# A change to a kernel

A Trainium2 kernel in Tile. Each change is traced through the code before it is run; then its result is given, and at the end why.

## The inputs

From the reference program:

~~~python
D_MODEL = 1024
BATCH = 1
SEQ = 2048
DEPTH = 1
DEC_BATCH = 8
DEC_SEQ = 4
PAST_LEN = 8192
PAGE_SIZE = 128
HEAD_DIM = 64
N_ATT_HEADS = 8
ATT_WIDTH = N_ATT_HEADS * HEAD_DIM
ATT_SCALE = HEAD_DIM ** -0.5
DILATED_GROUPS = ((128, 1), (512, 4), (2048, 16))
WINDOW_MAX = 2048
BAND_BLOCK = 128
ROPE_THETA = 10000.0
N_RET_HEADS = 4
RET_QK_DIM = 64
RET_V_DIM = 128
RET_QK_WIDTH = N_RET_HEADS * RET_QK_DIM
RET_V_WIDTH = N_RET_HEADS * RET_V_DIM
RET_CHUNK = 128
MIX_WIDTH = RET_V_WIDTH + ATT_WIDTH
IN_WIDTHS = (RET_QK_WIDTH, RET_QK_WIDTH, RET_V_WIDTH, RET_V_WIDTH, ATT_WIDTH, ATT_WIDTH, ATT_WIDTH)
IN_WIDTH = 2 * RET_QK_WIDTH + 2 * RET_V_WIDTH + 3 * ATT_WIDTH
D_FF = -(-8 * D_MODEL // (3 * 256)) * 256
N_MOD = 6
EPS = 1e-6
kernel_name = 'hymba_retention_dilated_attn_step'
_drawn_inputs = setup_inputs
def setup_inputs(seed: int = 0) -> dict:
    key = jax.random.key(seed)
    ks = jax.random.split(key, 18)
    buf = min(WINDOW_MAX, PAST_LEN)
    def nrm(k, shape, scale):
        return jax.random.normal(k, shape, jnp.float32) * scale
    return {
        'x_prompt': nrm(ks[0], (BATCH, SEQ, D_MODEL), 1.0),
        'x_sample': nrm(ks[1], (DEC_BATCH, DEC_SEQ, D_MODEL), 1.0),
        'cache_attn_k': nrm(ks[2], (DEPTH, DEC_BATCH, buf, N_ATT_HEADS, HEAD_DIM), 1.0),
        'cache_attn_v': nrm(ks[3], (DEPTH, DEC_BATCH, buf, N_ATT_HEADS, HEAD_DIM), 1.0),
        'state_ret': nrm(ks[4], (DEPTH, DEC_BATCH, N_RET_HEADS, RET_QK_DIM, RET_V_DIM), 1.0),
        'c_prompt': nrm(ks[5], (BATCH, D_MODEL), 1.0),
        'c_sample': nrm(ks[6], (DEC_BATCH, D_MODEL), 1.0),
        'w_ada': nrm(ks[7], (DEPTH, D_MODEL, N_MOD * D_MODEL), 0.5 * D_MODEL ** -0.5),
        'b_ada': nrm(ks[8], (DEPTH, N_MOD * D_MODEL), 0.02),
        'norm1_g': 1.0 + nrm(ks[9], (DEPTH, D_MODEL), 0.02),
        'w_in': nrm(ks[10], (DEPTH, D_MODEL, IN_WIDTH), D_MODEL ** -0.5),
        'w_out': nrm(ks[11], (DEPTH, MIX_WIDTH, D_MODEL), MIX_WIDTH ** -0.5),
        'norm2_g': 1.0 + nrm(ks[12], (DEPTH, D_MODEL), 0.02),
        'w_gate': nrm(ks[13], (DEPTH, D_MODEL, D_FF), D_MODEL ** -0.5),
        'w_up': nrm(ks[14], (DEPTH, D_MODEL, D_FF), D_MODEL ** -0.5),
        'w_down': nrm(ks[15], (DEPTH, D_FF, D_MODEL), D_FF ** -0.5),
        'final_g': 1.0 + nrm(ks[16], (D_MODEL,), 0.02),
    }
def setup_inputs(seed=0):
    import zlib
    import numpy as np
    out = dict(_drawn_inputs(seed))
    spreads = {}
    factors = {'cache_attn_k': 2.982, 'norm2_g': 8.0, 'final_g': 2.853}
    for name, (base, spread) in spreads.items():
        noise = np.random.default_rng([zlib.crc32(name.encode()), seed]).standard_normal(out[name].shape)
        drawn = base * np.exp(spread * noise) if base else spread * noise
        out[name] = jnp.asarray(drawn.astype(out[name].dtype))
    for name, factor in factors.items():
        out[name] = (out[name] * factor).astype(out[name].dtype)
    return out
~~~

## The kernel

This version passes the check below. Parts that the changes do not touch are left out, as marked.

~~~python
from contextlib import ExitStack
import concourse.bass as bass
import concourse.tile as tile
from concourse import mybir
from concourse._compat import with_exitstack
F32 = mybir.dt.float32
F32R = mybir.dt.float32r
AF = mybir.ActivationFunctionType
ALU = mybir.AluOpType
PSUM = bass.MemoryType.PSUM
DRAM = bass.MemoryType.DRAM
T, DM, NS, NB, NT4 = 2048, 1024, 32, 8, 4
HD, NAH, NRH, RV = 64, 8, 4, 128
DFF, NFF = 2816, 22
EPS = 1e-6
# ... lines 16 to 84 left out
def hybrid_step(ctx: ExitStack, tc: tile.TileContext, i: dict, o: dict):
    nc = tc.nc
    pe, act, dve, pool, sp = nc.tensor, nc.scalar, nc.vector, nc.gpsimd, nc.sync
    def f32(ap):
        return ap.bitcast(F32)
    def rr(ap):
        return ap.bitcast(F32R)
    def dma(dst, src, q=None):
# ... lines 93 to 106 left out
        def pools(name, bufs, space=None):
# ... lines 108 to 145 left out
    def rotate(dst, src, tab, kind, tmp_pool, np_, name):
        t1 = tmp_pool.tile([np_, 512], F32, tag="rt1", name="rt1")
        t2 = tmp_pool.tile([np_, 512], F32, tag="rt2", name="rt2")
# ... lines 149 to 176 left out
    def phase_in(after):
# ... lines 178 to 206 left out
        xts, xns, s3s = {}, {}, {}
# ... lines 208 to 246 left out
                    t = wraw.tile([128, 512], F32, tag="raw", name="raw")
# ... lines 248 to 294 left out
        B = {}
# ... lines 296 to 309 left out
        def rest_mm(x):
            n, q = divmod(x, 4)
            hi, lo = B.pop(("s", x))
            if q == 0:
                B["p"] = psz.tile([128, 512], F32, tag="z", name="adaps")
# ... lines 315 to 338 left out
        def sumsq(x, key, np_):
            s3 = s3s[key] = sm.tile([128, 3], F32, tag="s3", name="s3")[0:np_]
# ... lines 341 to 383 left out
        def xs_b():
# ... lines 385 to 391 left out
            for b in range(NB):
# ... lines 393 to 395 left out
                dve.tensor_tensor(tv[:, :, b], tv[:, :, b], b_, ALU.add)
            tf = t[:, 0:2, :].rearrange("p a n -> p (a n)").rearrange("p (k n) -> p k n", k=8)
            act.copy(hsT[:, :, 0:32], tf)
            dve.tensor_tensor(hsT[:, :, 32:64], tf, f32(hsT[:, :, 0:32]), ALU.subtract)
        def qk_out(t, which, z):
# ... lines 401 to 403 left out
            pool.tensor_tensor(lo, z, f32(hi), ALU.subtract)
# ... lines 405 to 421 left out
        def gemm(t, j, part=None, between=None):
# ... lines 423 to 428 left out
            elif t in EARLY:
# ... lines 430 to 440 left out
        def evac(t, c, ps):
# ... lines 442 to 449 left out
            elif c == 1:
# ... lines 451 to 453 left out
            elif c == 2:
# ... lines 455 to 457 left out
            elif c in (3, 4):
# ... lines 459 to 463 left out
            else:
# ... lines 465 to 470 left out
                pool.tensor_tensor(v[:, :, 0:64], zv, f32(v[:, :, 64:128]), ALU.subtract)
# ... lines 472 to 478 left out
        def sample_chunk(c, j):
# ... lines 480 to 485 left out
            s = zp.tile([128, 512], F32, tag="z", name="zs")[0:NS]
            act.copy(s, ps[32:64, :])
            dve.tensor_tensor(s, ps[0:32, :], s, ALU.add)
            if c in (0, 3, 4):
                rotate(s, s, rots[:, 1 if c else 0].rearrange("p (o a) v d -> p o a v d", o=1), max(0, c - 2), rp, NS, "s")
            elif c == 2:
# ... lines 492 to 519 left out
        at = {
            2: [(load_x, 1)],
            3: [(wl,)],
            4: [(norm_a, 0), (wl,), (load_bada, AO[3])],
            5: [(wl,)],
            6: [(norm_x, 0)],
# ... lines 526 to 533 left out
        for x in range(18):
# ... lines 535 to 540 left out
            n, q = divmod(x - 4 - ML, 4)
# ... lines 542 to 545 left out
            n, q = divmod(x - 3 - ML, 4)
            if 0 <= n < 4 and q == 0:
                ada_sum(n)
            for f, *a in at.get(x, ()):
# ... lines 550 to 570 left out
        for j, (hf, c) in enumerate(jobs):
            final = j == len(jobs) - 1
            late = j >= len(jobs) - 2
            if final:
                close_weights()
            elif late:
                close_early()
            for s in range(8):
                t = hf * 8 + s
                if late:
                    next(after)
# ... lines 582 to 585 left out
                m = {(0, 0): s + 2, (0, 4): s, (0, 5): s + 8}.get((hf, c))
                end = 8 if c == 0 else 16
                first = hf == 0 and c == 0
# ... lines 589 to 596 left out
                if first and s == 5:
                    load_xs()
                    sumsq(XS["x"], "s", NS)
# ... lines 600 to 609 left out
                if late:
                    next(after)
                if hf == 0 and 1 <= j <= 4:
# ... lines 613 to 618 left out
                elif j == 0 and s == 7:
# ... lines 620 to 632 left out
            if hf == 0:
# ... lines 634 to 637 left out
    def attention(after):
# ... lines 639 to 682 left out
        def row_max(h, gi):
# ... lines 684 to 687 left out
            for step, t0, prev, _, _, mc in groups[gi]:
# ... lines 689 to 698 left out
            for s, n, mc, off in todo:
                dve.tensor_tensor_reduce(out=junk[:, off - n:off], in0=s, in1=mask[:, 256 - n:256], scale=1.0, scalar=-3.0e38,
                                         op0=ALU.add, op1=ALU.max, accum_out=d["m"][:, mc:mc + 1])
# ... lines 702 to 716 left out
        def stats2(h):
# ... lines 718 to 723 left out
            dve.scalar_tensor_tensor(n[:, 1], r[:, 0], -1.0, f32(n[:, 0]), ALU.mult, ALU.subtract)
# ... lines 725 to 729 left out
        def weights(h, gi):
# ... lines 731 to 740 left out
            for x, (step, t0, _, nxt, kt, _) in enumerate(groups[gi]):
# ... lines 742 to 758 left out
            (dve if gi in DV[h] else pool).tensor_tensor(lo[:, 0:off], p[:, 0:off], f32(hi[:, 0:off]), ALU.subtract)
            return h, gi, hi, lo
        ACC = {}
        def values(h, gi, hi, lo):
# ... lines 763 to 770 left out
            for j, (step, t0, _, nxt, kt, _) in enumerate(groups[gi]):
                n = 256 if nxt else 128
                for e in range(n // 128):
                    q0 = t0 + 128 * step * e
                    cs = slice(off + 128 * e, off + 128 * e + 128)
                    if step == 16:
                        todo.append(("d", slice(128 * j, 128 * j + 128), step, kt, cs))
                    else:
                        todo.append((q0 // 512, q0 % 512 // (128 if step == 1 else 1), step, kt, cs))
                off += n
            for x, (b, oc, step, kt, cs) in enumerate(todo):
# ... lines 782 to 789 left out
                if step == 16:
                    o_ = ACC[b][:, oc]
                elif step == 4:
                    o_ = ACC[b][:, 128 * oc:128 * oc + 128]
                else:
                    o_ = ACC[b].rearrange("p (r w i) -> p w r i", r=4, w=4)[:, oc]
                ph, pl = hi[:, cs], lo[:, cs]
# ... lines 797 to 804 left out
            elif (gi - 4) % 4 == 3:
                s = slice(512 * bank, 512 * bank + 512)
                y = d["y"][:, s].rearrange("p (i r) -> p r i", r=4)
                dve.tensor_tensor(y, ACC.pop(bank)[0:66].rearrange("p (r i) -> p r i", r=4), y, ALU.add)
# ... lines 809 to 841 left out
        def ones(t):
            for x, v in ((3, 1.0), (2, 0.0)):
                dve.tensor_scalar(t[x][64:66], zero[64:66, 0:1].to_broadcast([2, T]), v, None, ALU.add)
# ... lines 845 to 862 left out
        def early(h):
            for x in range(10):
                row_max(h, 2 * x)
                row_max(h, 2 * x + 1)
                yield
            for f in (stats1, stats1w, None, stats1r, None, stats2, stats2w, None, stats2r):
                if f:
                    f(h)
                yield
        WAIT = 7
        C1 = 25
        for _ in range(WAIT):
            yield
        calls = WAIT
        for _ in early(0):
# ... lines 878 to 881 left out
            yield
        ahead = early(1)
        while calls < 32:
            calls += 1
            if calls >= C1:
                next(ahead)
            yield
# ... lines 889 to 903 left out
        for t in [v16] + v1s + v4s:
            pool.tensor_scalar(t[:, :, 128:130], zero[:, 0:32].rearrange("p (b d) -> p b d", d=2), 1.0, None, ALU.add)
# ... lines 906 to 913 left out
        for n in range(last + 8):
            tick()
            h, s = divmod(n, NG)
# ... lines 917 to 920 left out
            next(ahead, None)
# ... lines 922 to 949 left out
            if n == NAH * NG - 1:
                while closes:
                    closes.pop()()
                close_right()
                next(after)
            if n == last:
                close_left()
            if n >= NAH * NG:
                next(after)
        settle()
        close_low()
    def mixing(after, R):
# ... lines 962 to 975 left out
        S = {}
        def r0_(c):
            if c < 16:
                z = zin.tile([128, 1280], F32, tag="z", name="rz")
                kT = qkp.tile([128, 2, 128], F32, tag="kT", name="rkT")
                cs = slice(c * 128, c * 128 + 128)
                for e in range(2):
                    dma(qpad[c % 5][64 * e:64 * e + 64, e::2], d_rT[0:256, cs].rearrange("(k e d) n -> e d k n", e=2, d=64)[e])
                dma(kT, d_rT[256:512, cs].rearrange("(k p) n -> p k n", p=128))
                dma(z, d_r[cs, :])
# ... lines 986 to 998 left out
        def r3(c):
# ... lines 1000 to 1006 left out
            up = pR.tile([128, 2, 256], F32, tag="r", name="rup")
            for pr in range(2):
                pe.matmul(up[:, pr], d["kz"][:, pr * 128:(pr + 1) * 128], z[:, 256 + pr * 256:512 + pr * 256], start=(pr == 0),
# ... lines 1010 to 1014 left out
            pool.tensor_tensor(st4[:, 1], st4[:, 0], epx, ALU.add)
            pool.tensor_tensor(st4[:, 2], st4[:, 1], nhalf, ALU.pow)
            for h in range(4):
                pr, off = h // 2, 64 * (h % 2)
                r = rs[off:off + 64, pr, :]
                u = up[off:off + 64, pr, off * 2:off * 2 + 128]
                if c:
                    dve.scalar_tensor_tensor(r, r, _gpow(h, 128), u, ALU.mult, ALU.add)
# ... lines 1023 to 1035 left out
        def sa1():
# ... lines 1037 to 1043 left out
            for e in range(2):
                ps = slice(64 * e, 64 * e + 64)
                src = pt[ps, 0:128].rearrange("p (k b t) -> p k b t", k=4, t=4)
                hi, lo = (qb[ps].rearrange("p (k x) -> p k x", k=4)[:, :, 0:512].rearrange("p k (b y) -> p k b y", y=64)
                          [:, :, :, 32 * a + 4 * e:32 * a + 4 * e + 4] for a in range(2))
                act.copy(hi, src)
                todo.append((lo, src, hi))
            for lo, src, hi in todo:
                dve.tensor_tensor(lo, src, f32(hi), ALU.subtract)
# ... lines 1053 to 1084 left out
        def sr5():
# ... lines 1086 to 1089 left out
            pool.tensor_scalar(st4s[:, 1], st4s[:, 0], 1.0 / RV, EPS, ALU.mult, ALU.add)
# ... lines 1091 to 1098 left out
        def sr6():
# ... lines 1100 to 1104 left out
            dve.tensor_tensor(mixs[:, 0:4, 32:64], v, f32(mixs[:, 0:4, 0:32]), ALU.subtract)
# ... lines 1106 to 1110 left out
        def su(b):
# ... lines 1112 to 1116 left out
            for h in range(4):
                pr, off = h // 2, 64 * (h % 2)
                r = st0[off:off + 64, b, pr, :]
                dve.scalar_tensor_tensor(r, r, _gpow(h, 4), pu[off:off + 64, pr * 256 + 2 * off:pr * 256 + 2 * off + 128], ALU.mult,
                                         ALU.add)
# ... lines 1122 to 1124 left out
        raw, KT, VH, B = {}, {}, {}, {}
        def load_kv(which, x, t=None):
            if not 0 <= x < NP:
                return
            b, n = divmod(x, 7)
            if t is None:
                t = kvp.tile([128, 512], F32, tag=which, name=f"s{which}")
            raw[which, x] = t
# ... lines 1133 to 1137 left out
            if which == "v" and n == 0:
                vn = raw["n", b] = sw1.tile([4, 512], F32, tag="vn", name="vn")
                dma(vn, d_zs[4 * b:4 * b + 4, 2560:3072])
        def k_T(x):
            k = raw.pop(("k", x))
# ... lines 1143 to 1149 left out
            dve.tensor_tensor(kl, v, f32(kh), ALU.subtract)
            KT[x] = (kh, kl)
        def scores(x):
            b, n = divmod(x, 7)
            kh, kl = KT.pop(x)
            if n == 0:
                B[b] = dict(S=swk.tile([32, 900], F32, tag="S", name="sS"), m=sms.tile([32, 4], F32, tag="m", name="sm"))
            if n in (0, 4):
                B[b]["ps"] = pS.tile([128, 512], F32, tag="s", name="sps")
            d = B[b]
# ... lines 1160 to 1169 left out
            if n in (3, 6):
                hf = n // 4
                w = 388 if hf else 512
                S_ = d["S"][:, 512 * hf:512 * hf + w]
                dve.tensor_tensor(S_, ps[32:64, 0:w], smask[:, 512 * hf:512 * hf + w], ALU.add)
                dve.tensor_tensor_reduce(out=S_, in0=ps[0:32, 0:w], in1=S_, scale=1.0, scalar=-3.0e38, op0=ALU.add,
                                         op1=ALU.max, accum_out=d["m"][:, hf:hf + 1])
# ... lines 1177 to 1182 left out
        def weights_T(b):
            S_ = B[b]["S"]
# ... lines 1185 to 1188 left out
            PT = B[b]["PT"] = swk.tile([128, 8, 64], F32R, tag="PT", name="PT")
# ... lines 1190 to 1192 left out
            dve.tensor_tensor(PT[:, 0:7, 32:64], pv, f32(PT[:, 0:7, 0:32]), ALU.subtract)
            dve.tensor_tensor(PT[0:4, 7, 32:64], pt[0:4, 224:256], f32(PT[0:4, 7, 0:32]), ALU.subtract)
        def v_split(x):
            b, n = divmod(x, 7)
            v = raw.pop(("v", x))
# ... lines 1198 to 1200 left out
            pool.tensor_tensor(vl, v, f32(vh), ALU.subtract)
            VH[x] = (vh, vl)
            if n == 0:
                vn = raw.pop(("n", b))
# ... lines 1205 to 1207 left out
                pool.tensor_tensor(vnl, vn, f32(vnh), ALU.subtract)
                VH["n", b] = (vnh, vnl)
        def values(x):
            b, n = divmod(x, 7)
            d = B[b]
# ... lines 1213 to 1217 left out
            if n == 6:
# ... lines 1219 to 1222 left out
                dve.tensor_tensor(t, po[0:32], t, ALU.add)
                dve.scalar_tensor_tensor(t, t, d["m"][:, 3:4], sblk, ALU.mult, ALU.mult)
        def gather(b):
            t = B.pop(b)["t"]
# ... lines 1227 to 1231 left out
            dve.tensor_tensor(mixs[:, 4:8, 32 + 4 * b:36 + 4 * b], v, f32(mixs[:, 4:8, 4 * b:4 * b + 4]), ALU.subtract)
# ... lines 1233 to 1253 left out
        yield
# ... lines 1255 to 1259 left out
        def ret(t):
            k, p = divmod(t, 2)
# ... lines 1262 to 1287 left out
        zs = tre.tile([NS, 2560], F32, name="zs")
        pool.memset(qz, 0.0)
        pool.memset(qd, 0.0)
        for t in range(RPRE):
# ... lines 1292 to 1298 left out
            yield
# ... lines 1300 to 1303 left out
        for s in range(-RLEAD, NP + VL + 2 + VD):
# ... lines 1305 to 1344 left out
            b, n = divmod(s - 7 - KL, 7)
# ... lines 1346 to 1349 left out
            b, n = divmod(s - VL - 8 - VD, 7)
# ... lines 1351 to 1356 left out
            if s < 0:
                yield
# ... lines 1359 to 1364 left out
            if s >= S_OUT and (s < NP + KL or (s - NP - KL) % 2 == 0):
                next(after)
# ... lines 1367 to 1369 left out
    def phase_out(R, ff):
# ... lines 1371 to 1376 left out
        smo = P("osm", 4)
# ... lines 1378 to 1381 left out
        w = [wp.tile([128, 8, DM], F32R, name=f"wo{a}") for a in range(2)]
        g1 = one.tile([128, DM], F32, name="g1b")
# ... lines 1384 to 1394 left out
        def split(x):
            if x < len(halves):
# ... lines 1397 to 1406 left out
                eng.tensor_tensor(lo, m, f32(hi), ALU.subtract)
                load(x + 3)
        def load_x(t):
            x = Xs[t] = xp.tile([128, DM], F32, tag="x", name="ox")
            dma(x, i["x_prompt"][0, t * 128:(t + 1) * 128, :])
        RAW = {}
        def w_load(k):
            t = RAW[k] = (xp, x1p, xnp)[k % 3].tile([128, DM], F32, tag=("x", "x1", "xn")[k % 3], name="wor")
            dma(t, i["w_out"][0, k * 128:(k + 1) * 128, :])
        def w_split(k):
            t = RAW.pop(k)
            act.copy(w[0][:, k], t)
            dve.tensor_tensor(w[1][:, k], t, f32(w[0][:, k]), ALU.subtract)
        w_load(0)
        w_load(1)
        yield
        for k in range(8):
# ... lines 1424 to 1426 left out
            elif k == 6:
                load(0)
                load(1)
                dma(g1, d_g[0:1, 0, :].to_broadcast([128, DM]))
# ... lines 1431 to 1433 left out
            yield
        def stage1(t):
            pss = PSS[t] = [R["a"].tile([128, 512], F32, tag="a", name="oz") for _ in range(2)]
            for g in range(2):
                hi, lo = L.pop((t, g))
                for c in range(2):
                    cs = slice(c * 512, c * 512 + 512)
                    for k in range(4):
                        wh, wl = (a[:, 4 * g + k, cs] for a in w)
# ... lines 1443 to 1445 left out
                    yield
        def stage1e(t):
            pss = PSS.pop(t)
            x = Xs.pop(t)
            x1 = x1p.tile([128, DM], F32, tag="x1", name="x1")
            s3 = smo.tile([128, 4], F32, tag="s3", name="os3")
            xn = Xn[t] = xnp.tile([128, DM], F32, tag="xn", name="oxn")
            for c, ps in enumerate(pss):
                cs = slice(c * 512, c * 512 + 512)
                dve.tensor_tensor(x1[:, cs], ps, g1[:, cs], ALU.mult)
                dve.tensor_tensor(x1[:, cs], x1[:, cs], x[:, cs], ALU.add)
                act.activation(xn[:, cs], x1[:, cs], AF.Square, accum_out=s3[:, c:c + 1])
            later(d_x1[t * 128:(t + 1) * 128, :], x1)
            pool.tensor_tensor(s3[:, 0:1], s3[:, 0:1], s3[:, 1:2], ALU.add)
            pool.tensor_scalar(s3[:, 2:3], s3[:, 0:1], 1.0 / DM, EPS, ALU.mult, ALU.add)
            pool.tensor_tensor(s3[:, 3:4], s3[:, 2:3], nhalf[:, 0:1], ALU.pow)
            dve.tensor_scalar(xn, x1, s3[:, 3:4], None, ALU.mult)
        def stage2(t):
            xn = Xn.pop(t)
            h = h_p.tile([128, 8, 128], F32, tag="h", name="oh")
            for g in range(2):
# ... lines 1467 to 1469 left out
                for k in range(4):
# ... lines 1471 to 1474 left out
                    else:
                        dve.tensor_scalar(h[:, kk], v, modA[1][:, kk, 0:1], modB[1][:, kk, 0:1], ALU.mult, ALU.add)
            p = (t + 2) // 6
            j, q = divmod(t - TP[p], NT[p])
# ... lines 1479 to 1484 left out
        def put_out():
            for a in OUT:
                dma(*a)
            OUT.clear()
        def combine(b11, b21, b12, b22, t1, t2, t4):
            dve.tensor_tensor(t1, b12, b11, ALU.subtract)
            dve.tensor_tensor(t2, b22, t1, ALU.subtract)
            dve.tensor_tensor(b12, b22, b12, ALU.subtract)
            dve.tensor_tensor(t4, b21, t2, ALU.subtract)
# ... lines 1494 to 1500 stand in the diff
                act.copy(hi, src[x])
                pool.tensor_tensor(lo, src[x], f32(hi), ALU.subtract)
            def stage(x, dst):
                put(x, dst)
                for a in range(2):
                    OUT.append((d_B[p][a][:, x, :, qs], dst[a]))
            def out(x, dst):
                if p == 0 and x < 6:
                    put(x, [a[:, :, qs] for a in R["B"][x]])
# ... lines 1510 to 1523 stand in the diff
        def sample1():
            SM["ps"] = []
            for c in range(2):
                cs = slice(c * 512, c * 512 + 512)
                ps = R["b"].tile([128, 512], F32, tag="b", name="ozs")
                SM["ps"].append(ps)
                for a in range(2):
# ... lines 1531 to 1541 stand in the diff
                dve.tensor_tensor(x, x, t, ALU.add)
                act.activation(t, x, AF.Square, accum_out=s3[:, c:c + 1])
            later(d_x1s, SM["xs"])
            pool.tensor_tensor(s3[:, 2:3], s3[:, 0:1], s3[:, 1:2], ALU.add)
            pool.tensor_scalar(s3[:, 3:4], s3[:, 2:3], 1.0 / DM, EPS, ALU.mult, ALU.add)
            pool.tensor_tensor(s3[:, 4:5], s3[:, 3:4], nhalf[0:NS, 0:1], ALU.pow)
        def sample1x():
            dve.tensor_scalar(SM["g"], SM["xs"], SM["s3"][:, 4:5], None, ALU.mult)
        def sample2():
            xn = SM["g"]
            pt = R["b"].tile([128, 512], F32, tag="b", name="oTs")
# ... lines 1553 to 1559 stand in the diff
                dve.tensor_tensor(tv[:, :, b], v[:, :, b], modA[1][:, :, 1 + b:2 + b].to_broadcast([128, 8, 4]), ALU.mult)
# ... lines 1561 to 1567 stand in the diff
            for a, b in enumerate((hi, lo)):
                OUT.append((d_B[2][a].rearrange("p x k n -> p (x k) n")[:, :, 384:400], b.rearrange("p x k n -> p (x k) n")))
        for x in range(R["idle"]):
            yield
        P, close_a = group("right")
        R["a"] = P("opz", 4, PSUM)
        split(0)
        split(1)
        yield
        for x, _ in enumerate(stage1(order[0])):
            if x < 2:
                split(2 + x)
            yield
        stage1e(order[0])
        load_x(order[1])
        st = stage1(order[1])
        for x in range(3):
            next(st)
            if x < 2:
                split(4 + x)
            yield
        next(st)
# ... lines 1590 to 1593 left out
        R["raw"] = [pre.tile([128, DM], F32, name=f"raw{x}") for x in range(3)]
        R["ops"] = [[pre.tile([128, 4, 128], F32R, name=f"op{x}{a}") for a in range(2)] for x in range(6)]
# ... lines 1596 to 1599 left out
        R["B"] = [[pre.tile([128, 4, 256], F32R, name=f"B{x}{a}") for a in range(2)] for x in range(6)]
# ... lines 1601 to 1605 left out
        for n in range(1, 16):
            tick()
            put_out()
            if n > 1:
                for q, _ in enumerate(stage1(order[n])):
                    if q < 2:
                        split(2 * n + 2 + q)
                    if q == 1:
# ... lines 1614 to 1627 stand in the diff
            if "b" in HELD:
# ... lines 1629 to 1646 stand in the diff
        NP_ = NFF // 2
        NG = 3 * NP_
# ... lines 1649 to 1686 stand in the diff
                if p:
                    BO[p, x] = BIG[(7 * p - 7 + x) % 8]
                for a, t in enumerate(BO[p, x]):
                    dma(t[:, :, 0:NCH[p]], d_B[p][a][:, x])
        LEAD = 5
        built = [0]
        def build():
            s = built[0]
            built[0] += 1
            if s < 14 * NG:
                g_build(s)
# ... lines 1698 to 1706 stand in the diff
        build()
        yield
# ... lines 1709 to 1732 stand in the diff
            OFF.clear()
# ... lines 1734 to 1742 stand in the diff
            xh, xl = (t[:, :, 0:n] for t in BO[p, x])
            ps = R["ab"[w]].tile([128, 512], F32, tag="ab"[w], name="fg")[:, 0:n]
            for k in range(4):
                pe.matmul(ps, hi[:, k], xh[:, k], start=(k == 0), stop=False)
                pe.matmul(ps, hi[:, k], xl[:, k], start=False, stop=False)
            for k in range(4):
                pe.matmul(ps, lo[:, k], xh[:, k], start=False, stop=(k == 3))
            put_off()
            if x == 0:
                t = PT[w, 0] = up.tile([128, 400], F32, tag=f"p{w}", name="fp")[:, 0:n]
                act.copy(t, ps)
            elif x < 3:
                t = PT[w, x] = up.tile([128, 400], F32, tag=f"u{w}", name="fu")[:, 0:n]
                dve.tensor_tensor(t, ps, PT[w, x - 1], ALU.add)
            else:
                out = (None, None, None, (1, 1), (0, 0), (1, 0), (0, 1))[x]
                if w == 0:
                    v = SG[out] = sgp.tile([128, 400], F32, tag="sg", name="sg")[:, 0:n]
                else:
                    v = up.tile([128, 400], F32, tag="c", name="fc")[:, 0:n]
                dve.tensor_tensor(v, ps, PT[w, (2, 0, 2, 1)[x - 3]], ALU.add)
                if x == 3:
                    t = PT[w, 1]
                    dve.tensor_tensor(t, ps, t, ALU.add)
# ... lines 1767 to 1772 left out
                        f = 2 * j + out[0]
                        m = 128 * NT[p]
                        t0 = 128 * TP[p] + m * out[1]
                        later(d_ff[f][:, t0:t0 + m], sg[:, 0:m])
                        if m < n:
                            later(d_ff[f][:, T + 16 * out[1]:T + 16 * out[1] + 16], sg[:, m:n])
                    OFF.append(end)
            if w == 1 and x % 2:
# ... lines 1781 to 1794 stand in the diff
        def d_raw(q, x):
            if q < ND:
                hf, m = divmod(q, NP_)
                f = 2 * m + x % 2
                t = DR[q, x] = RAW[4 * (q % 2) + x]
                dma(t, i["w_down"][0, f * 128:f * 128 + 128, :] if x > 1 else d_ff[f][:, hf * HT:hf * HT + HT])
                if hf == 0 and x < 2:
                    t = DR[q, "s", x] = fsp.tile([128, 32], F32, tag="r", name="fsr")
                    dma(t, d_ff[f][:, T:T + NS])
        DB = [(0, 0), (1, 0), (2, 0), (3, 0), (2, 1), (3, 1), (0, 1), (1, 1)]
        DO = {}
        def d_build(s):
            q, idx = divmod(s, 8)
            if q >= ND:
                return
            x, h = DB[idx]
            hs = slice(512 * h, 512 * h + 512)
            src = DR[q, x][:, hs]
            if x > 1 and h == 0 and q >= NP_:
                dve.tensor_tensor(DR[q, x], DR[q, x], g2, ALU.mult)
            slot = SEQ[(14 * NG + idx) % 8] + 8 * (q % 2)
            DO[q, x, h] = hi, lo = [a.rearrange("p k n -> p (k n)") for a in OPS[slot]]
            act.copy(hi, src)
            (dve if q == 0 and idx in (3, 7) else pool).tensor_tensor(lo, src, f32(hi), ALU.subtract)
            if x < 2 and h == 0 and (q, "s", x) in DR:
# ... lines 1820 to 1822 left out
                pool.tensor_tensor(fs[:, 32:64], t, f32(fs[:, 0:32]), ALU.subtract)
        for s in range(14 * NG):
            q, idx = divmod(s, 14)
            product(s)
            if idx == 8 and q == NP_:
                b_load(2, 0)
            while built[0] < s + 1 + LEAD:
                build()
# ... lines 1831 to 1839 left out
        RAW += [dw.tile([128, DM], F32, name=f"raw{x}") for x in range(6, 8)]
        OPS += [[dw.tile([128, 4, 128], F32R, name=f"op{x}{a}") for a in range(2)] for x in range(8, 16)]
        acc = [[dw.tile([128, DM], F32, name=f"acc{hf}{t}") for t in range(8)] for hf in range(2)]
        acs = dw.tile([64, DM], F32, name="accs")
        g2 = dw.tile([128, DM], F32, name="g2b")
        fg = dw.tile([128, DM], F32, name="fgb")
        asm, g2s = (dw.tile([128, DM], F32, name=f"fsp{x}")[0:NS] for x in range(2))
        smf = P("fsm", 4)
        xo = P("fx", 3)
        while built[0] < 14 * NG + 8:
            build()
        for x in range(4):
            d_raw(1, x)
        dma(g2, d_g[0:1, 1, :].to_broadcast([128, DM]))
        dma(fg, i["final_g"].rearrange("(o d) -> o d", o=1).to_broadcast([128, DM]))
        bank = [0]
        def down(qs, t, c):
            bank[0] ^= 1
            ps = R["ab"[bank[0]]].tile([128, 512], F32, tag="ab"[bank[0]], name="fd")
            cs = slice(c * 512, c * 512 + 512)
            todo = [(q, x) for q in qs for x in range(2)]
            if t == 8:
                for y, (q, x) in enumerate(todo):
                    for a in range(2):
                        pe.matmul(ps[0:64], DO[q, "s", x], DO[q, 2 + x, c][a], start=(y == 0 and a == 0),
                                  stop=(y == len(todo) - 1 and a == 1))
                to, ps = acs[:, cs], ps[0:64]
            else:
                tt = slice(t % 4 * 128, t % 4 * 128 + 128)
                for y, (q, x) in enumerate(todo):
                    d, f = DO[q, 2 + x, c], DO[q, x, t // 4]
                    pe.matmul(ps, f[0][:, tt], d[0], start=(y == 0), stop=False)
                    pe.matmul(ps, f[0][:, tt], d[1], start=False, stop=False)
                    pe.matmul(ps, f[1][:, tt], d[0], start=False, stop=(y == len(todo) - 1))
                to = acc[qs[0] // NP_][t][:, cs]
            if qs[0] == 0:
                act.copy(to, ps)
            else:
                dve.tensor_tensor(to, ps, to, ALU.add)
        X = {}
        def rows(hf, t):
            return slice(hf * HT + t * 128, hf * HT + t * 128 + 128)
        def of(hf, t):
            return acc[hf][t] if t < 8 else asm
        def fin_load(t):
            x = X[0, t] = xo.tile([128, DM], F32, tag="x", name="fx")
            if t < 8:
                dma(x, d_x1[rows(0, t), :])
            else:
                dma(x[0:NS], d_x1s)
                for b in range(NB):
                    dma(g2s[4 * b:4 * b + 4, :], d_g[1 + b:2 + b, 1, :].to_broadcast([4, DM]))
        def fin_scale(t):
            a = of(0, t)
            if t == 8:
                act.copy(a, acs[32:64])
                dve.tensor_tensor(a, acs[0:32], a, ALU.add)
            pool.tensor_tensor(a, a, g2 if t < 8 else g2s, ALU.mult)
            pool.tensor_tensor(a, a, X[0, t] if t < 8 else X[0, t][0:NS], ALU.add)
        def fin_rms(hf, t):
            np_ = 128 if t < 8 else NS
            if hf:
# ... lines 1902 to 1908 stand in the diff
            np_ = 128 if t < 8 else NS
            x = X.pop((hf, t))[0:np_]
            dve.scalar_tensor_tensor(x, of(hf, t), X.pop(("s", hf, t))[:, 2:3], fg[0:np_], ALU.mult, ALU.mult)
            if t < 8:
                dma(o["y_prompt"][0, rows(hf, t), :], x)
            else:
                dma(o["y_sample"].rearrange("b t d -> (b t) d"), x)
        def fin0(t, step):
            if step == 0:
                fin_load(t)
            elif step == 3:
                fin_scale(t)
            elif step == 5:
                fin_rms(0, t)
            elif step == 7:
                fin_out(0, t)
        for q in range(ND - 2):
            hf = q // NP_
            for t in range(8 if hf else 9):
                for c in range(2):
                    down([q], t, c)
                if t < 8:
                    build()
                    if q == 8:
                        dma(acc[1][t], d_x1[rows(1, t), :])
                    if hf:
                        fin0(q - NP_, t)
# ... lines 1936 to 1950 stand in the diff
                fin_rms(1, LAST[n - 1])
        fin_rms(1, LAST[-1])
        fin_out(1, LAST[-2])
        fin_out(1, LAST[-1])
        close_down()
        close_gw()
        for f in R["close"]:
            f()
    def tail(R):
        ff = phase_ff(R)
        yield from phase_out(R, ff)
        for _ in ff:
            pass
    with tc.manual_schedule():
        R = {}
# ... lines 1966 to 1969 left out
        for g in (att, mix, tl):
            for _ in g:
# ... lines 1972 to 1977 left out
def kernel(**inputs):
# ... lines 1979 to 1983 left out
    def give(key, a):
        a = np.ascontiguousarray(a)
        arrays[f"in_{key}"] = a
        ins[key] = nc.dram_tensor(f"in_{key}", a.shape, mybir.dt.from_np(a.dtype), kind="ExternalInput").ap()
# ... lines 1988 to 1996 left out
    return tuple(r.results[0][f"out_{name}"] for name, _ in _OUTS)
~~~

## The check

Each version is built for the chip and then run in the instruction-level simulator with its race detector on. The run must end, and the outputs must be finite and agree with the reference within bounds. A version can fail by a data race, a semaphore race, a deadlock, NaN or inf, wrong values, a read of memory that it has not written, or a refusal by the build. The simulator fills memory that was never written with NaN and refuses most reads of bytes that still belong to an earlier tile. Tile gives a tile its slot at its first write; tiles of one tag take their slots in the order in which the code first writes them, while other ready work may be reordered; a deadlock over slots is found when the kernel is built. The race detector takes semaphore waits and drains, with what follows from them, as order. Queue order serves between TensorE's matmuls and transposes, except in the row-tile case below; on another engine it does not order a compute instruction's write after an earlier compute instruction's read, whatever the distance. It also counts as data races, when nothing orders them, two engines on one PSUM bank and 32-partition quadrant, reads included; two matmuls from different row tiles of one tiling mode into one bank and quadrant; and two Pool instructions in which different Q7 cores both read or both write the same 16 partitions, the cores being counted from each operand's start partition. A wait on an engine's compute instruction covers its earlier compute instructions. Most reads of SBUF or PSUM bytes last written under another tensor's name are refused, padding included.

## Change 1, to the kernel above

~~~diff
--- before.py
+++ after.py
@@ -1494,7 +1494,11 @@
             return [b11, t2, b12, t1, b21, t4, b22]
         def blocks(h0, h1, p, q):
             qs = slice(q * 128, q * 128 + 128)
-            t1, t2, t4 = (R["t"][0].tile([128, 4, 128], F32, tag="t", name="oc") for _ in range(3))
+            if "late" in R:
+                t1, t2 = (R["st"][2][:, 512 * x:512 * x + 512].rearrange("p (k n) -> p k n", k=4) for x in range(2))
+                t4 = f32(R["late"][6][1])
+            else:
+                t1, t2, t4 = (R["t"][0].tile([128, 4, 128], F32, tag="t", name="oc") for _ in range(3))
             src = combine(h0[:, 0:4], h0[:, 4:8], h1[:, 0:4], h1[:, 4:8], t1, t2, t4)
             def put(x, dst):
                 hi, lo = dst
@@ -1510,14 +1514,14 @@
                 else:
                     stage(x, dst)
             for x in range(4):
-                out(x, R["ops"][x])
+                out(x, R["late"][x] if "late" in R else R["ops"][x])
             def rest():
                 for x in range(4, 7):
-                    out(x, R["late"][x - 4] if "late" in R else R["ops"][x - 4])
+                    out(x, R["late"][x] if "late" in R else R["ops"][x - 4])
             HELD["rest"] = rest
         SM = {}
         def sample0():
-            SM["g"], SM["xs"] = (r[0:NS] for r in R["raw"][0:2])
+            SM["g"], SM["xs"] = (r[0:NS] for r in R["st"][0:2])
             for b in range(NB):
                 dma(SM["g"][4 * b:4 * b + 4, :], d_g[1 + b:2 + b, 0, :].to_broadcast([4, DM]))
             dma(SM["xs"], i["x_sample"].rearrange("b t d -> (b t) d"))
@@ -1531,11 +1535,11 @@
                     for k in range(8):
                         pe.matmul(ps[0:64], mixs[:, k, :], w[a][:, k, cs], start=(a == 0 and k == 0), stop=(a == 1 and k == 7))
         def sample1e():
-            s3 = SM["s3"] = smo.tile([128, 5], F32, tag="s3s", name="os3s")[0:NS]
+            s3 = SM["s3"] = R["st"][3]
             for c, ps in enumerate(SM["ps"]):
                 cs = slice(c * 512, c * 512 + 512)
                 x, g = SM["xs"][:, cs], SM["g"][:, cs]
-                t = R["raw"][2][0:NS, cs]
+                t = R["st"][2][0:NS, cs]
                 act.copy(t, ps[32:64])
                 dve.tensor_tensor(t, ps[0:32], t, ALU.add)
                 dve.tensor_tensor(t, t, g, ALU.mult)
@@ -1553,7 +1557,7 @@
             v = pt[:, 0:256].rearrange("p (k b t) -> p k b t", k=8, t=4)
             for k in range(8):
                 pe.transpose(pt[:, k * 32:(k + 1) * 32], xn[:, k * 128:k * 128 + 128], ident[0:NS, 0:NS])
-            raw = R["raw"][2]
+            raw = R["st"][2]
             t = raw[:, 0:256].rearrange("p (k n) -> p k n", k=8)
             tv = t.rearrange("p k (b t) -> p k b t", t=4)
             for b in range(NB):
@@ -1561,7 +1565,7 @@
                 dve.tensor_tensor(tv[:, :, b], tv[:, :, b], modB[1][:, :, 1 + b:2 + b].to_broadcast([128, 8, 4]), ALU.add)
             tmp = [raw[:, 256 + 64 * x:320 + 64 * x].rearrange("p (k n) -> p k n", k=4) for x in range(3)]
             src = combine(t[:, 0:4, 0:16], t[:, 4:8, 0:16], t[:, 0:4, 16:32], t[:, 4:8, 16:32], *tmp)
-            hi, lo = (a.rearrange("p k n -> p (k n)")[:, 0:448].rearrange("p (x k n) -> p x k n", x=7, k=4) for a in R["ops"][3])
+            hi, lo = (a.rearrange("p k n -> p (k n)")[:, 0:448].rearrange("p (x k n) -> p x k n", x=7, k=4) for a in R["late"][0])
             for x, b in enumerate(src):
                 act.copy(hi[:, x], b)
                 dve.tensor_tensor(lo[:, x], b, f32(hi[:, x]), ALU.subtract)
@@ -1614,14 +1618,8 @@
                         rest()
                     if n == 15 and q == Q2:
                         stage2(order[n - 1])
-            if n == 11:
-                sample2()
             if n < 15:
                 stage2(order[n - 1])
-            if n == 8:
-                sample0()
-            if n == 9:
-                sample1()
             if 12 <= n < 16:
                 next(ff)
             stage1e(order[n])
@@ -1629,18 +1627,18 @@
                 blocks(*HELD.pop("b"))
             if n + 1 < 16:
                 load_x(order[n + 1])
-            if n == 9:
-                sample1e()
-            if n == 10:
-                sample1x()
+        sample1()
         close_w()
         put_out()
         next(ff)
+        sample0()
         tick()
         stage2(order[15])
+        next(ff)
         blocks(*HELD.pop("b"))
         rest()
         put_out()
+        R["hooks"] = {3: sample1e, 6: sample1x, 16: sample2, 20: put_out}
         settle()
         close_right()
     def phase_ff(R):
@@ -1649,38 +1647,42 @@
         RAW, OPS = R["raw"], R["ops"]
         BO = {(0, x): t for x, t in enumerate(R["B"])}
         GR, GT = {}, {}
-        SEQ = [4, 5, 6, 7, 0, 1, 2, 3]
+        SEQ = [4, 5, 0, 1, 2, 3, 6, 7]
         def g_load(q, x):
             if q < NG:
                 t = GR[q, x] = RAW[(4 * q + x) % 6].rearrange("p (k n) -> p k n", k=4)
                 src = (i["w_gate"], i["w_up"])[x % 2]
                 j, k = q % NP_, x // 2
                 dma(t, src[0, k * 512:k * 512 + 512, j * 256:j * 256 + 256].rearrange("(k p) n -> p k n", p=128))
+        def place(q, idx):
+            return divmod(idx, 2) if q else (idx % 7, idx // 7)
         def g_build(s):
             q, idx = divmod(s, 14)
-            x, w = divmod(idx, 2)
+            x, w = place(q, idx)
             a11, a21 = (GR[q, w][:, :, 128 * e:128 * e + 128] for e in range(2))
-            if x >= 1:
-                a12, a22 = (GR[q, 2 + w][:, :, 128 * e:128 * e + 128] for e in range(2))
+            a12, a22 = (GR[q, 2 + w][:, :, 128 * e:128 * e + 128] for e in range(2))
             def tmp(n):
                 t = GT[w, n] = R["t"][w].tile([128, 4, 128], F32, tag="t", name=f"s{n}")
                 return t
-            if x == 1:
+            if x == 0:
                 s1, s2 = tmp(1), tmp(2)
                 dve.tensor_tensor(s1, a21, a22, ALU.add)
                 dve.tensor_tensor(s2, s1, a11, ALU.subtract)
-            if x == 2:
+            if x == 1:
                 dve.tensor_tensor(tmp(3), a11, a21, ALU.subtract)
-            if x == 4:
-                dve.tensor_tensor(tmp(4), a12, GT[w, 2], ALU.subtract)
-            src = (a11, GT.get((w, 2)), GT.get((w, 3)), GT.get((w, 1)), a12 if x else None, a22 if x else None, GT.get((w, 4)))[x]
+            src = (a11, GT.get((w, 2)), GT.get((w, 3)), GT.get((w, 1)), a12, a22, GT.get((w, 4)))[x]
             hi, lo = OPS[SEQ[s % 8]]
             act.copy(hi, src)
             eng = dve if q < NP_ and (x == 5 or x == 2 and w == 0) else pool
             eng.tensor_tensor(lo, src, f32(hi), ALU.subtract)
-            if idx in (0, 1) and q:
+            if x == 3:
+                dve.tensor_tensor(tmp(4), a12, GT[w, 2], ALU.subtract)
+            if q == 0:
+                if idx in (11, 12):
+                    g_load(1, idx - 9)
+            elif idx in (0, 1):
                 g_load(q + 1, idx)
-            if idx in (6, 7):
+            elif idx in (6, 7):
                 g_load(q + 1, idx - 4)
         def b_load(p, x):
             if p < 3:
@@ -1698,9 +1700,9 @@
             else:
                 d_build(s - 14 * NG)
         g_load(0, 0)
+        g_load(0, 2)
+        yield
         g_load(0, 1)
-        yield
-        g_load(0, 2)
         yield
         build()
         yield
@@ -1709,24 +1711,26 @@
         P, close_g0 = group("left")
         more = P("fmore", 1)
         BO[0, 6] = [more.tile([128, 4, 256], F32R, name=f"B6{a}") for a in range(2)]
-        R["late"] = [[more.tile([128, 4, 128], F32R, name=f"late{x}{a}") for a in range(2)] for x in range(3)]
+        R["late"] = [[more.tile([128, 4, 128], F32R, name=f"late{x}{a}") for a in range(2)] for x in range(7)]
+        R["st"] = [more.tile([128, DM], F32, name=f"st{x}") for x in range(3)] + [more.tile([NS, 5], F32, name="st3")]
+        b_load(0, 6)
+        yield
+        while built[0] < LEAD:
+            build()
         yield
         Q, close_gw = group("right")
         gw = Q("fgw", 1)
         RAW += [gw.tile([128, DM], F32, name=f"raw{x}") for x in range(3, 6)]
         OPS += [[gw.tile([128, 4, 128], F32R, name=f"op{x}{a}") for a in range(2)] for x in range(6, 8)]
         Q, close_g = group("right")
+        big = Q("fbig", 1)
+        BIG = [[big.tile([128, 4, 400], F32R, name=f"B0{a}") for a in range(2)]]
         R["t"].append(Q("ftb", 3))
+        up = Q("fup", 2)
+        sgp = Q("fsg", 5)
         g_load(0, 3)
         for x in range(2):
             g_load(1, x)
-        b_load(0, 6)
-        while built[0] < LEAD:
-            build()
-        up = Q("fup", 2)
-        sgp = Q("fsg", 6)
-        big = Q("fbig", 1)
-        BIG = [[big.tile([128, 4, 400], F32R, name=f"B{x}{a}") for a in range(2)] for x in range(3)]
         OFF = []
         def put_off():
             todo = OFF[:]
@@ -1734,9 +1738,10 @@
             for f in todo:
                 f()
         PT, SG = {}, {}
+        HOOKS = R["hooks"]
         def product(s):
             q, idx = divmod(s, 14)
-            x, w = divmod(idx, 2)
+            x, w = place(q, idx)
             p, j = divmod(q, NP_)
             n = NCH[p]
             hi, lo = OPS[SEQ[s % 8]]
@@ -1781,14 +1786,16 @@
                 tick()
             if w == 1 and j == NP_ - 1 and x < 6 and p == 1:
                 b_load(2, x + 1)
-            if w == 1 and q == 0 and 2 <= x < 5:
-                b_load(1, x - 2)
+            if s in HOOKS:
+                HOOKS[s]()
+            if s == 24:
+                b_load(1, 0)
             if s == 14 * NP_ - 1:
                 close_g0()
                 R["close_B"]()
                 lp = P("fbig", 1)
-                BIG.extend([lp.tile([128, 4, 400], F32R, name=f"B{x}{a}") for a in range(2)] for x in range(3, 8))
-                for y in range(3, 7):
+                BIG.extend([lp.tile([128, 4, 400], F32R, name=f"B{x}{a}") for a in range(2)] for x in range(1, 8))
+                for y in range(1, 7):
                     b_load(1, y)
         DR, fsp = {}, R["fs"]
         ND = 2 * NP_
@@ -1902,7 +1909,7 @@
                 X[hf, t] = xo.tile([128, DM], F32, tag="x", name="ft")
             s3 = smf.tile([128, 3], F32, tag="s3", name="fs3")[0:np_]
             act.activation(X[hf, t][0:np_], of(hf, t), AF.Square, accum_out=s3[:, 0:1])
-            pool.tensor_scalar(s3[:, 1:2], s3[:, 0:1], 1.0 / DM, EPS, ALU.mult, ALU.add)
+            (dve if hf else pool).tensor_scalar(s3[:, 1:2], s3[:, 0:1], 1.0 / DM, EPS, ALU.mult, ALU.add)
             pool.tensor_tensor(s3[:, 2:3], s3[:, 1:2], nhalf[0:np_, 0:1], ALU.pow)
             X["s", hf, t] = s3
         def fin_out(hf, t):
@@ -1936,15 +1943,15 @@
                 if t in (1, 3, 5, 7):
                     d_raw(q + 2, t // 2)
         q = ND - 2
-        for t in range(3):
+        for t in range(5):
             for c in range(2):
                 down([q], t, c)
-            for _ in range(3):
+            for _ in range(2):
                 build()
-        LAST = (0, 3, 1, 4, 2, 5, 6, 7)
+        LAST = (0, 5, 1, 6, 2, 3, 7, 4)
         for n, t in enumerate(LAST):
             for c in range(2):
-                down([q + 1] if t < 3 else [q, q + 1], t, c)
+                down([q + 1] if t < 5 else [q, q + 1], t, c)
             if n > 1:
                 fin_out(1, LAST[n - 2])
             if n:
~~~

### Trace

1. Inventory of the hunks.
- `blocks`: scratch `t1,t2,t4` comes from `st[2]` and `late[6][1]` once "late" exists, otherwise from pool `R["t"][0]`, tag "t". `out` uses `late[0..6]`.
- `sample0/1e/2`: `raw`, `smo` and `ops[3]` give way to `st` and `late[0]`.
- Loop: the sample calls leave n = 8 to 11. `sample1` runs before `close_w`; the others run after it or as hooks at s = 3, 6, 16, 20.
- `phase_ff` build: new `SEQ`, `place`, temporaries at x = 0, 1, 3, new `g_load` order.
- Pools: `late` 3 to 7 pairs, `st` added, early BIG 3 to 1, `fsg` 6 to 5, `b_load(0,6)` earlier.
- `product`: `place`, hooks, `b_load(1,0)` at s = 24, later BIG list of 7.
- Tail: one op moved to DVE, 5 tiles of `down`, new `LAST`.

2. When does each `next(ff)` stop? `g_load(0, 0)`, `g_load(0, 2)`, `yield` is stop 1 (n = 12). `g_load(0, 1)`, `yield` is stop 2 (n = 13). `build()`, `yield` is stop 3 (n = 14). The second `build()`, `yield` is stop 4 (n = 15). `fmore`, `late`, `st`, `b_load(0,6)` make stop 5, the first `next(ff)` after the loop. `while built[0] < LEAD` makes stop 6. So "late" is absent throughout the loop.

3. Final `blocks`, after stop 6. `t1,t2` are halves of `st[2]`; `t4` is `late[6][1]`, viewed as F32. In `rest`, x = 5 reads `t4` into `late[5]` before x = 6 overwrites `late[6][1]`. `combine` writes `t4` before any read. Shapes are [128,4,128] throughout. Nothing breaks here, and this block needs no tag "t" slot.

4. Blocks inside the loop still use the other branch: `t1, t2, t4 = (R["t"][0].tile([128, 4, 128], F32, tag="t", name="oc") ...)`. Who else holds tag "t" of that pool at the time? `tmp` in `g_build` does: `R["t"][w].tile([128, 4, 128], F32, tag="t", ...)`. In q = 0 the first seven indices have w = 0 through `place`, so all use `R["t"][0]`.

5. Old build order: s = 0 and s = 1 had x = 0 and took no temporary (`if x == 1:` made s1, s2). New: s = 0 at n = 14 runs `s1, s2 = tmp(1), tmp(2)` and writes both. Their last reads are `GT[(w, 1)]` as the x = 3 source and `tmp(4)` reading `GT[w, 2]`, also at x = 3, i.e. s = 3. That is emitted in stop 6, after the loop.

6. Is a block emitted between? In trip n = 14 the order is `stage2(order[13])`, `next(ff)` (s1 and s2 written), `stage1e(order[14])`, then `blocks(*HELD.pop("b"))` if "b" is held. Each block needs two token tiles, and the last arises from `order[15]`. With pairs in succession, blocks follow `order[11]`, `order[13]`, `order[15]`, so one runs at n = 14. With the natural order 10 to 15, blocks follow `order[13]` and `order[14]` too. `order` itself is left out, but either arrangement places a block after s = 0.

7. Slot count. That block first-writes t1, t2, t4 behind s1 and s2, so five tiles of one tag are live: t1 and t2 are sources until the first four `out` calls, t4 until `rest`. The count of `R["t"][0]` stands in a line left out. The passing code needs three: three "oc" tiles per block, and s1, s2, s3 followed by tmp(4) after s1 is read. The sister pool is `Q("ftb", 3)`. The new place of `tmp(4)`, after the s1 reads at x = 3, also works with three.

8. With three slots: s1 and s2 hold two, t1 takes the third, and t2 needs s1's slot. s1's last reader is build s = 3, later in the program. The DVE queue is strict FIFO, and `combine` on DVE stands ahead of the later DVE work. At n = 15, build s = 1 writes tmp(3) on DVE behind the blocked `combine`. The source order is kept by `tc.manual_schedule()`. t2 waits on a release that can only follow t2: a cycle, found when the kernel is built. Four slots would stop at t4 instead; five would clear it.

9. PSUM: `sample1` holds two "b" tiles until s = 3. Products 0 to 6 have w = 0 and take tag "a". The transposes of `stage2(order[15])` lie between; their tag is left out. `R["a"]` has 4 banks of 8, leaving up to 4 for "b", so two held plus two is feasible. Banks do not collide between live tiles.

10. Samples: `sample0` fills `st[0]`, `st[1]` by DMA before hook 3 reads them. `s3` columns 0 and 1 come from `accum_out`, columns 2 to 4 from Pool, before column 4 is read at s = 6. `late[0]` is rewritten at s = 16, after its staging DMA was emitted by `put_out()`, and dependency tracking orders that. Hook 20 sends the sample columns to `d_B[2]`, loaded no earlier than q = 11. Whether `modA` and `ident` outlive `close_right` is left out.

11. `b_load(0,6)` before the final block reads `d_B[0]`. TP/NT put p = 0 at tokens 0 to 3, and `late` previously staged x = 4, 5, 6, which is needed only for p other than 0. So the final block is not p = 0.

12. Loads: `g_load(1,2)` at idx 11 overwrites RAW[0], last used by w = 0. `g_load(1,3)` at idx 12 overwrites RAW[1], whose last read is at x = 1 of w = 1. `g_load(0,3)` fills RAW[3] before idx 7. OPS for s = 0 to 4 are 4, 5, 0, 1, 2, all existing before `gw`.

13. BIG: (1,0) goes to 0, (1,1..6) to 1..6, (2,0) to 7, (2,x+1) to slot x after its last product. Right-hand space falls by 25600 + 1600 bytes, and left grows by 16384 + 12288 plus the small tile. The total cannot be formed.

14. Tail: 10 builds cover the 8 needed; `LAST` is a permutation of 0 to 7, with t < 5 matching the five early tiles. `fin_rms` on DVE is legal, as all its operands are in SBUF.

15. The tag "t" cycle at n = 14 is met at build, ahead of anything the simulator could show. It rests on the pool having fewer than five slots, which the printed evidence favours. The forecast is a slot deadlock; if the pool is larger, the remaining places appear to hold.

Verdict before the run: it deadlocks (chance of passing: 38 in 100).

### Result

The version deadlocked.

~~~text
DeadlockException: Deadlock detected!
Tile oc_16435 (needed by I-16438, InstTensorTensor from kernel.py::1491) is waiting for a slot of tag 't' of pool 'fta62' (bufs=3); all of that tag's slots are held by oc_16434, s1_16415, s2_16416.
If the tiles on a line above must be live at the same time, raise bufs= for their tag or give some of them another tag.
  line 2001, in kernel: with tile.TileContext(nc) as tc:
~~~

## Trying a fix

Step 8 found this cycle. Tag 't' of pool 'fta62' has bufs=3: s1_16415, s2_16416 and oc_16434 hold the slots, and the next oc_16435 waits. The repair must delay the temporaries from build s = 0 until no block takes "oc" tiles, needing no extra space.

~~~diff
--- before.py
+++ after.py
@@ -1705,7 +1705,5 @@
         g_load(0, 1)
         yield
-        build()
         yield
-        build()
         yield
         P, close_g0 = group("left")
~~~

Both early builds move into `while built[0] < LEAD`, after the loop; all yields stay, so each `next(ff)` keeps its place. Loop blocks then have three slots to themselves, and the final block uses `st` and `late`. Builds 0 to 4 fit in three slots because `tmp(4)` follows the last read of s1. No memory is added. The left-out space totals, PSUM counts and lifetimes of `modA` and `ident` remain the risk. Chance of passing: 73 in 100.

The patched version passed the check.

The run confirms that no slot cycle is left and that nothing it hid fails the check; the patched version was not run on a chip. The patch cures the fault but gives up running builds 0 and 1 during trips n = 14 and 15. "The repair must delay" is too strong: more slots or another tag would serve, space allowing. Dropping one early build, so that build 0 runs in trip n = 15, would suffice only if no block follows it in that trip, which rests on the left-out `order`.

## Why change 1 failed

The rule, given with the check, is that a tile takes its slot at its first write, in code order per tag, so the last read that would free a slot for it must not itself have to wait for that write. Before the change, builds 0 and 1 both had x = 0, and `if x == 1:` made their first temporaries no earlier than build 2, after the loop's last block.

On a chip. The build stops while the instructions are being ordered, so no program exists and nothing reaches a chip.

The trace in hindsight. Step 8 decided it: t2 blocked behind s1, s2 and t1.

Step 11 is false: "needed only for p other than 0". `out` skips staging only when `p == 0 and x < 6`, so x = 6 is staged for p = 0 as well, which is what `b_load(0, 6)` loads. The passing run likely settles that the last block is not p = 0.

Step 7's guess of three slots was right. Step 6 rested on the left-out `order`; the patched version has no build inside the loop, so its pass does not settle whether a block runs at n = 15. Step 8's appeal to `tc.manual_schedule()` was unprinted behaviour. The cycle likely closes without it: in build 3, which holds the last reads of s1 and s2, those of s1 also overwrite `R["ops"][1]`, which the block's `out(1, ...)` fills from t2 unless its p is 0, and the block at n = 14 is likely not p = 0; the last read of s2 first-writes `tmp(4)`, a tile of the same tag, which takes its slot after t2 in code order.

Step 8's "Four slots would stop at t4 instead" is unsupported: once t2 is written, the last reads of t1, in `out(3, ...)`, are on ACT and Pool and need no t4, so t4 could take t1's slot.

To carry over. When a change makes an earlier step take temporaries from a shared pool tag, count every tile of that tag live between their first write and last read, including those of interleaved code, and, where they outnumber the slots, check that the last read that must free a slot does not depend on the first write that waits for it.
